# A change to a kernel

A Trainium2 kernel in raw Bass. Each change is traced through the code before it is run; then its result is given, and at the end why.

## The inputs

From the reference program:

~~~python
D_MODEL = 1024
BATCH = 1
SEQ = 1024
DEPTH = 1
DEC_BATCH = 8
DEC_SEQ = 4
PAST_LEN = 512
PAGE_SIZE = 128
N_BRANCH = 4
BRANCH_W = D_MODEL // 4
H_A = 4
HD_A = BRANCH_W // H_A
Q_BLOCK = 128
SB_BIAS_INIT = -8.0
H_B = 4
DK_B = BRANCH_W // H_B
DV_B = BRANCH_W // H_B
CHUNK_B = 64
W_C = BRANCH_W
H_C = 4
CONV_C = 4
RG_C = 8.0
W_D = BRANCH_W
POOL_WINDOWS = (2, 4, 8, 16)
POOL_G = len(POOL_WINDOWS)
POOL_HIST = max(POOL_WINDOWS) - 1
D_FF = 2816
CONV_F = 3
D_PLE = 256
EPS = 1e-6
IN_SIZES = (BRANCH_W,) * 10 + (N_BRANCH * D_MODEL,)
F32 = jnp.float32
kernel_name = 'hybrid_sb_hgrn2_rglru_pool_decoder_step'
~~~

The reference program's inputs, by name, type and shape:

~~~text
x_prompt: float32 [1, 1024, 1024]
x_sample: float32 [8, 4, 1024]
cache_k: float32 [1, 40, 128, 4, 64]
cache_v: float32 [1, 40, 128, 4, 64]
state_hgrn: float32 [1, 8, 4, 64, 64]
state_rglru_h: float32 [1, 8, 256]
state_rglru_conv: float32 [1, 8, 3, 256]
state_pool: float32 [1, 8, 15, 256]
state_ffn_conv: float32 [1, 8, 2, 5632]
page_table: int32 [8, 4]
p_prompt: float32 [1, 1, 1024, 256]
p_sample: float32 [1, 8, 4, 256]
norm_mix: float32 [1, 1024]
w_in: float32 [1, 1024, 6656]
q_norm: float32 [1, 64]
k_norm: float32 [1, 64]
sb_bias: float32 [1, 4]
lb_logits: float32 [1, 256]
hgrn_norm: float32 [1, 64]
conv_c_w: float32 [1, 4, 256]
conv_c_b: float32 [1, 256]
w_rg_a: float32 [1, 4, 64, 64]
b_rg_a: float32 [1, 256]
w_rg_x: float32 [1, 4, 64, 64]
b_rg_x: float32 [1, 256]
lam: float32 [1, 256]
w_pool: float32 [1, 4, 64, 64]
pool_scale: float32 [1, 256]
w_branch: float32 [1, 4, 256, 1024]
w_out: float32 [1, 1024, 1024]
norm_ffn: float32 [1, 1024]
w_up: float32 [1, 1024, 5632]
conv_f_w: float32 [1, 3, 5632]
conv_f_b: float32 [1, 5632]
w_down: float32 [1, 2816, 1024]
norm_ple: float32 [1, 1024]
w_ple_gate: float32 [1, 1024, 1024]
w_ple: float32 [1, 256, 1024]
~~~

## The kernel

This version passes the check below. Parts that the changes do not touch are left out, as marked.

~~~python
from contextlib import ExitStack
import numpy as np
import concourse.bass as bass
from concourse import mybir
F32 = mybir.dt.float32
F32R = mybir.dt.float32r
I32 = mybir.dt.int32
ALU = mybir.AluOpType
ACT = mybir.ActivationFunctionType
ds = bass.ds
P = 128
D = 1024
SEQ = 1024
DB, DL = 8, 4
NS = DB * DL
T = SEQ + NS
KD = D // P
# ... lines 18 to 22 left out
FF = 2816
NF = FF // P
DPLE = 256
KP = DPLE // P
# ... lines 27 to 29 left out
SPAN = T // 3
SPANS = tuple((g * SPAN, SPAN) for g in range(3))
HIST = 15
EXT = HIST + SEQ + DB * (HIST + DL)
XD, GC, GB, QA = range(8, 16, 2)
# ... lines 35 to 42 left out
def table(*entries):
    at, n = {}, 0
    for name, width in entries:
        at[name] = n
# ... lines 47 to 55 left out
LATE = 8 - EARLY
UP = KD // 2
PLE = UP + NF
DOWN_BANKS = (0, 1, 2, 6, 7, 3, 4, 5)
PIECES = 3 * KD
# ... lines 61 to 66 left out
SPLITS = ZB + FILLS
MLO, ULO = SPLITS, SPLITS + 4 * LATE
# ... lines 69 to 72 left out
ITEMS = 4 * NCH + 1
# ... lines 74 to 83 left out
def parts(place):
    first = 0
# ... lines 86 to 90 left out
assert sum(n for _, n in PLACES) == 3 * FILLS
# ... lines 92 to 98 left out
class Link:
    def __init__(self, eng, sem):
        self.eng, self.sem, self.base, self.n = eng, sem, 0, 0
    def __call__(self, *inss):
        for ins in inss:
# ... lines 104 to 106 left out
    def rounds(self, times, body):
        first = self.n
        body(0)
        per = self.n - first
        with self.eng.Fori(1, times) as i:
            self.base, self.n = i * per, first
            body(i)
            assert self.n == first + per
        self.base, self.n = 0, first + times * per
def rounds(eng, times, body):
    body(0)
    with eng.Fori(1, times) as i:
        body(i)
def wait_prior(eng, sem, value):
    if not isinstance(value, int) or value > 0:
        eng.wait_ge(sem, value)
def program(nc, a, o):
    with ExitStack() as ctx:
        def sb(name, shape, dt=F32):
            return ctx.enter_context(nc.sbuf_tensor(name, shape, dt))
        sems = {}
        def S(name):
            if name not in sems:
                sems[name] = ctx.enter_context(nc.semaphore(name))
            return sems[name]
# ... lines 132 to 135 left out
        fpar = sb("fpar", [P, NF, 8])
        small = sb("small", [P, 96])
        pt = sb("pt", [1, DB * PAGES], I32)
        arena_at = -(-nc.sbuf_base // 32) * 32
        H = sb("H", [P, KD, T])
        BIG = sb("BIG", [P, 16 * T + NR])
        assert nc.sbuf_base == arena_at + 4 * (24 * T + NR)
        FH = sb("FH", [P, NF, 2, DB, 2])
        FO = sb("FO", [P, NF, 2, 18])
        Z = BIG[:, 0:16 * T].rearrange("p (c t) -> p c t", c=16)
        R0 = 16 * T
        ps = [ctx.enter_context(nc.psum_tensor(f"ps{s}", [P, 1536], F32)) for s in range(2)]
        pst = [ctx.enter_context(nc.psum_tensor(f"pst{s}", [P, 512], F32)) for s in range(2)]
        gates = nc.dram_tensor("gates", (FILLS, P, T), F32, kind="Internal").ap()
        spill = nc.dram_tensor("spill", (2, P, 2, T), F32, kind="Internal").ap()
        def rounded(name, word, *shape):
            at = arena_at + 4 * (8 * T + word)
            return nc.alloc_sbuf_tensor_at(name, [P, *shape], F32R, offset=at, align_bytes=32)[:]
        def pc(name, j=0, n=1):
            return par[:, PAR[name] + j:PAR[name] + j + n]
        def cc(name, n=P, j=0, p=P):
            return con[0:p, CON[name] + j:CON[name] + j + n]
        class Region:
            def __init__(self, at=0):
                self.at = R0 + at
            def take(self, *shape):
                n = 1
                for s in shape:
                    n *= s
                v = BIG[:, self.at:self.at + n]
                self.at += n
                assert self.at <= R0 + NR, self.at - R0
                names = "abcd"[:len(shape)]
                if len(shape) > 1:
                    v = v.rearrange(f"p ({' '.join(names)}) -> p {' '.join(names)}",
                                    **{x: s for x, s in zip(names, shape)})
                return v
        RING_AT = 16096
        GST_AT = RING_AT + 6 * KD * P
        Hu = Z[:, 0:KD, :]
        xs = Region().take(KD, T)
# ... lines 177 to 193 left out
        FB = r.take(2, T)
        QB = r.take(2, T)
# ... lines 196 to 223 left out
        wTs, wTn = FOf[:, 0:PAST], FOf[0:NS, PAST:PAST + P]
# ... lines 225 to 229 left out
        r = Region()
        MIX = r.take(KD, T)
        at = RING_AT - 5 * T - 2 * KD * P
        assert at >= KD * T
        r = Region(at)
        early = r.take(EARLY, T)
        SIG = r.take(2, T)
        mwb = r.take(2, 4, 2, P)
        assert r.at == R0 + RING_AT
        uraw = r.take(2, KD, P)
        Uh = rounded("Uh", r.at, 2, KD, P)
# ... lines 241 to 259 stand in the diff
            return ps[s].rearrange("p (g t) -> p g t", g=3)[:, :, 0:SPAN]
        def spans(x):
            return (x.rearrange("p o (g t) -> p (o g) t", g=3) if len(x.shape) == 3 else
                    x.rearrange("p (g t) -> p g t", g=3))
        def m_slot(u):
            return u % 2 if u < EARLY else 1
        block = ctx.enter_context(nc.Block())
        @block.sync
        def _(sp):
            sp.dma_start(zw[:, 0], a["wz"][0]).then_inc(S("zk_in0"), 16)
            sp.dma_start(par[:], a["par"]).then_inc(S("params_in"), 16)
            for k in range(KD):
                sp.dma_start(xs[:, k, :], a["x"][k]).then_inc(S(f"x_in{X_SEMS[k]}"), 16)
                if k == KD - 3:
                    sp.dma_start(con[:], a["con"]).then_inc(S(f"x_in{X_SEMS[-1]}"), 16)
# ... lines 275 to 283 left out
            sp.dma_start(fpar[:], a["fpar"]).then_inc(S("tables_in"), 16)
            sp.dma_start(FH[:], a["fhist"]).then_inc(S("tables_in"), 16)
# ... lines 286 to 296 left out
            def z_wait(user):
                sp.wait_ge(S(f"z_free{USERS.index(user) % 2}"), USERS.index(user) // 2 + 1)
# ... lines 299 to 415 left out
            with sp.Fori(1, 4) as i:
                tiles(i, lambda half: outer("wo", i, half))
                for q in range(2):
                    sp.wait_ge(S(f"x_in{q}"), i * 16 + 16)
                    sp.dma_start(X[:, ds(i * 2 + q, 1), :], a["x"][ds(i * 2 + q, 1)].rearrange("o p t -> p o t"))\
                        .then_inc(S(f"x_in{q}"), 16)
            up_weights(0)
            up_weights(1)
            sp.wait_ge(S("n2_h"), 8)
            sp.dma_start(draw, a["wd"][0]).then_inc(S("d_in"), 16)
            with sp.Fori(1, 11) as i:
                up_weights(i * 2)
                sp.wait_ge(S("d_lo"), i)
                sp.dma_start(draw, a["wd"][ds(i, 1)].rearrange("o p k d m -> (o p) k d m")).then_inc(S("d_in"), 16)
# ... lines 430 to 433 left out
            sp.wait_ge(S("d_lo"), NF // 2)
            sp.dma_start(draw, a["wpl"]).then_inc(S("d_in"), 16)
            sp.wait_ge(S("g_ready"), NF)
            sp.dma_start(V, a["pe"]).then_inc(S("pe_in"), 16)
            sp.wait_ge(S("d_added"), 11 * PIECES)
# ... lines 439 to 445 left out
        def _(pe):
            def dense(out, w, rhs, kk, first=True, last=True):
                ins = None
                for k in range(kk):
                    for g, (t0, n) in enumerate(SPANS):
                        ins = nc.tensor.matmul(psb(3 * out + g), w[:, k], rhs[:, k, t0:t0 + n],
                                               start=first and k == 0, stop=last and k == kk - 1)
                return ins
            def whole(out, w, rhs, first=True, last=True):
                for g, (t0, n) in enumerate(SPANS):
                    ins = nc.tensor.matmul(psb(3 * out + g), w, rhs[:, t0:t0 + n], start=first, stop=last)
                return ins
            def fill(p, halves=(0, 1)):
                u, part = divmod(p, 3)
                if 0 in halves:
                    if part == 0:
                        pe.wait_ge(S("w_lo"), ZB + u + 1)
                    if fill_before(p):
                        pe.wait_ge(S("gate_out"), fill_before(p))
                for k in range(4 * halves[0], 4 * halves[-1] + 4):
                    for w, x in ((Uh, Hh), (Uh, Hl), (Ul, Hh)):
                        ins = nc.tensor.matmul(psb(fill_bank(p)), w[:, u % 2, k], x[:, k, part * PART:part * PART + PART],
# ... lines 468 to 482 stand in the diff
                    pe.wait_ge(S("n1_ss"), 8)
                    for g, (t0, n) in enumerate(SPANS):
                        if g == 2:
                            pe.wait_ge(S("n1_ln"), 1)
                        nc.tensor.matmul(pst[g % 2][:, 0:n], cc("mean"), SS[:, t0:t0 + n], start=True, stop=True)\
                            .then_inc(S("norm_sum"), 1)
# ... lines 489 to 493 left out
                    if s or k == KD - 1:
                        ins.then_inc(S("zc_done"), 1)
            def slot_of(user):
                n = USERS.index(user)
                pe.wait_ge(S(f"z_free{n % 2}"), n // 2)
                return n % 2
# ... lines 500 to 506 stand in the diff
                whole(slot_of(user), w, x).then_inc(S("cd_done"), 1)
            def turned_v(n, x):
                for g in range(3):
                    m = 3 * n + g
                    if m >= 2:
                        pe.wait_ge(S("vt_free"), m - 1)
                    for c in range(4 * g, min(4 * g + 4, NCH + 1)):
                        w = P if c < NCH else NS
                        ins = nc.tensor.transpose(pst[m % 2][0:w, (c % 4) * P:(c % 4) * P + P], x[:, c * P:c * P + w],
                                                  cc("ident"))
                    ins.then_inc(S("vt_done"), 1)
            for k in range(KD):
                pe.wait_ge(S("h_lo"), k + 1)
                for s in range(2):
                    if k == 0:
                        slot_of(("XD0", "XD1")[s])
                        pe.wait_ge(S("w_lo"), s + 1)
# ... lines 524 to 719 left out
            for s in range(ITEMS + 2):
# ... lines 721 to 732 left out
                ahead = head_of(s + 2) if s + 2 < ITEMS else None
# ... lines 734 to 747 left out
            pe.sem_inc(S("as_pv"), 1)
            pe.wait_ge(S("as_out"), 3)
            for e in range(2):
                for i in range(2):
                    ins = nc.tensor.transpose(pst[0][:, (2 * e + i) * P:(2 * e + i) * P + P],
                                              osb[:, e * HW + i * P:e * HW + i * P + P], cc("ident"))
            ins.then_inc(S("as_pv"), 1)
            pe.wait_ge(S("a_over"), 2)
            def m_round(i):
                for u in range(8):
# ... lines 758 to 760 left out
                    if u == 4:
                        pe.wait_ge(S("mb_in"), i * 16 + 16)
                    if u >= EARLY:
                        v = u - EARLY
                        pe.wait_ge(S("w_lo"), i * LATE + (MLO + v + 1))
                        if v == 0:
# ... lines 767 to 773 stand in the diff
                        wait_prior(pe, S("m_pfree"), i * 8 + (u - 1))
                    if u >= EARLY or u == 1:
                        wait_prior(pe, S("m_pfree"), i * 8 + (u if u > 1 else 0))
                    if isinstance(i, int) and u == 2:
                        pe.wait_ge(S("c_rows"), 32)
                    if isinstance(i, int) and u == 3:
                        pe.wait_ge(S("d_rows"), 32)
                    dense(m_slot(u), mwb[:, q, n], Z[:, BRANCH_AT[n]:BRANCH_AT[n] + 2, :], 2)\
# ... lines 782 to 803 stand in the diff
                    elif n == 0:
# ... lines 805 to 858 stand in the diff
            link = Link(act, S("act_chain"))
            def rstd(src, dst):
                link(nc.scalar.activation(spans(dst), src, ACT.Ln, bias=epsc))
                return nc.scalar.activation(dst, dst, ACT.Exp, scale=-0.5)
            epsc = small[:, 90:91]
            act.wait_ge(S("lam_steps"), 1)
            for k in range(KD):
                act.wait_ge(S(f"x_in{X_SEMS[k]}"), X_COUNTS[k])
                if k >= 2:
                    act.wait_ge(S("n1_ss"), k - 1)
                nc.scalar.activation(SQ[:, k % 2], xs[:, k, :], ACT.Square).then_inc(S("n1_sq"), 1)
            act.preload_act_table_set("natural_log_exp_and_others")
            for g, (t0, n) in enumerate(SPANS):
                act.wait_ge(S("norm_sum"), g + 1)
                nc.scalar.activation(RS[:, t0:t0 + n], pst[g % 2][:, 0:n], ACT.Ln, bias=epsc).then_inc(S("n1_ln"), 1)
            act.wait_ge(S("n1_ln"), 3)
            nc.scalar.activation(RS, RS, ACT.Exp, scale=-0.5).then_inc(S("norm_rs"), 1)
            act.wait_ge(S("lam_steps"), 2)
            nc.scalar.activation(small[:, 4:6], small[:, 2:4], ACT.Exp, scale=-1.0).then_inc(S("c_exp"), 1)
            for k in range(KD):
                if k == 2:
                    for i in range(2):
                        act.wait_ge(S("zc_done"), KD + i)
                        nc.scalar.activation(spans(XC[:, i]), slab(i), ACT.Copy).then_inc(S(f"z_free{i}"), 1)
                act.wait_ge(S("h_n"), k + 1)
                nc.scalar.activation(Hh[:, k], xs[:, k, :], ACT.Copy).then_inc(S("h_hi"), 1)
            def z_out(user, dst):
                act.wait_ge(S("z_done"), RING.index(user) + 1)
                nc.scalar.activation(spans(dst), slab(USERS.index(user) % 2), ACT.Copy)\
                    .then_inc(S(f"z_free{USERS.index(user) % 2}"), 1)
            def z_wait(user):
                act.wait_ge(S(f"z_free{USERS.index(user) % 2}"), USERS.index(user) // 2 + 1)
            def rates(i):
                if i:
                    act.wait_ge(S("c_scanned"), i)
                for g, (dst, bias) in enumerate(((cR, "b_rg_a"), (cI, "b_rg_x"))):
                    act.wait_ge(S("cd_done"), (1, 5)[i] + g)
                    nc.scalar.activation(spans(dst), slab(g), ACT.Sigmoid, bias=pc(bias, i)).then_inc(S(f"z_free{g}"), 1)
                for g in range(2):
                    z_wait(f"C{i}{g}")
            def decay(i):
                link(nc.scalar.activation(cA, cR, ACT.Exp, scale=small[:, 20 + i:21 + i]))
                nc.scalar.activation(cB, cA, ACT.Square).then_inc(S("c_a"), 1)
                nc.scalar.activation(cR, cR, ACT.Tanh, scale=small[:, 22 + i:23 + i]).then_inc(S("c_a"), 1)
# ... lines 903 to 908 left out
            def turned_v(n):
                for g in range(3):
                    m = 3 * n + g
                    act.wait_ge(S("vt_done"), m + 1)
                    j, t0, nt, w = (n + 2) % 4, 4 * g, (4, 4, 1)[g], (P, P, NS)[g]
# ... lines 914 to 1057 left out
            def turned(s):
                n = head_of(s)
                for g in range(TURNS[s], TURNS[s + 1]):
# ... lines 1061 to 1069 left out
                    nc.scalar.activation(dst, src, ACT.Copy).then_inc(S("a_tfree"), 1)
            for s in range(ITEMS + 3):
# ... lines 1072 to 1075 left out
                if s == SAMPLE_AT + DB + 3:
                    act.wait_ge(S("as_sc"), 1)
                    nc.scalar.activation(sc[:, 0:PAST], ps[0][:, 512:512 + PAST], ACT.Copy).then_inc(S("as_out"), 1)
# ... lines 1079 to 1083 left out
            nc.scalar.activation(osb, ps[0][:, 0:512], ACT.Copy).then_inc(S("as_out"), 1)
            def late_high(i, v):
                act.wait_ge(S(f"uw_in{v % 2}"), i * (16 * LATES[v % 2]) + 16 * (v // 2 + 2))
                nc.scalar.activation(Uh[:, v % 2], uraw[:, v % 2], ACT.Copy).then_inc(S("late_hi"), 1)
            def m_round(i, last=False):
                for u in range(8):
                    if u < EARLY:
                        act.wait_ge(S(f"early_in{min(u, 1)}"), i * 16 + 16)
                    else:
                        act.wait_ge(S("m_gate"), i * LATE + (u - EARLY + 1))
# ... lines 1094 to 1099 left out
                if not last:
# ... lines 1101 to 1106 left out
            rounds(act, 3, m_round)
            m_round(3, True)
            def tile_high(r, half):
                act.wait_ge(S(f"uw_in{half}"), r * 16 + 16 * (4 * LATES[half] + 2))
                nc.scalar.activation(Uh[:, half], uraw[:, half], ACT.Copy).then_inc(S("late_hi"), 1)
            tile_high(0, 0)
            for k in range(KD):
                if k == 2:
# ... lines 1115 to 1136 stand in the diff
                    c = i * 2 + q
# ... lines 1138 to 1158 stand in the diff
                        if q == 1 and half == 0:
# ... lines 1160 to 1168 stand in the diff
            act.preload_act_table_set("natural_log_exp_and_others")
            for q in range(2):
# ... lines 1171 to 1178 stand in the diff
            for q in range(2):
# ... lines 1180 to 1199 stand in the diff
            rounds(act, 3, p_round)
            p_round(3, True)
        @block.vector
        def _(dve):
            v = nc.vector
            link = Link(dve, S("dve_chain"))
            v.memset(small[:, 90:91], EPS).then_inc(S("lam_steps"), 1)
            dve.wait_ge(S("params_in"), 16)
            for k in range(KD):
                dve.wait_ge(S(f"x_in{X_SEMS[k]}"), X_COUNTS[k])
                v.tensor_scalar(Hu[:, k, :], xs[:, k, :], pc("norm_mix", k), None, ALU.mult).then_inc(S("n1_x"), 1)
# ... lines 1211 to 1213 left out
                else:
                    dve.wait_ge(S("n1_ss"), k)
                    v.tensor_tensor(SS, SS, SQ[:, k % 2], ALU.add).then_inc(S("n1_ss"), 1)
# ... lines 1217 to 1219 left out
            dve.wait_ge(S("norm_rs"), 1)
            dve.wait_ge(S("n1_x"), KD)
            def h_norm(k):
                v.tensor_tensor(xs[:, k, :], Hu[:, k, :], RS, ALU.mult).then_inc(S("h_n"), 1)
            def h_low(k):
                dve.wait_ge(S("h_hi"), k + 1)
                dve.wait_ge(S("zc_done"), k + 1 if k < KD - 1 else KD + 1)
                v.tensor_tensor(Hl[:, k], xs[:, k, :], Hh[:, k].bitcast(F32), ALU.subtract).then_inc(S("h_lo"), 1)
# ... lines 1228 to 1251 left out
            for i in range(2):
# ... lines 1253 to 1257 left out
                ys = y[:, SEQ:T].rearrange("p (b t) -> p b t", b=DB)
# ... lines 1259 to 1316 left out
            for i in range(2):
                kk, qq, gg = FB[:, i], QB[:, i], Z[:, GB + i, :]
# ... lines 1319 to 1422 left out
            rs = nrs
# ... lines 1424 to 1476 left out
            dve.sem_inc(S("a_over"), 2)
            def mixed_low(k):
                dve.wait_ge(S("mix_hi"), k + 1)
                v.tensor_tensor(Ml[:, k], MIX[:, k], Hh[:, k].bitcast(F32), ALU.subtract).then_inc(S("mix_lo"), 1)
            def m_round(i, last=False):
                for q in range(2):
                    for n in range(4):
# ... lines 1484 to 1493 left out
                        if n == 0:
                            dve.sem_inc(S("m_added"), 1)
                        elif n < 3:
                            v.tensor_tensor(ACC, ACC, sig, ALU.add).then_inc(S("m_added"), 1)
                            dve.wait_ge(S("m_added"), i * 8 + (u + 1))
                        else:
                            c = i * 2 + q
                            dst = MIX[:, c:c + 1, :] if isinstance(i, int) else MIX[:, ds(c, 1), :]
                            v.tensor_tensor(dst, ACC.rearrange("p (o t) -> p o t", o=1),
                                            sig.rearrange("p (o t) -> p o t", o=1), ALU.add)\
                                .then_inc(S("m_added"), 1)
                            dve.wait_ge(S("m_added"), i * 8 + (u + 1))
                            dve.sem_inc(S("mix_ready"), 1)
            rounds(dve, 3, m_round)
# ... lines 1508 to 1541 stand in the diff
            dve.wait_ge(S("tables_in"), 64)
            def u_round(i):
                for q in range(2):
# ... lines 1545 to 1597 stand in the diff
                    wait_prior(dve, S(f"y_out{q}"), i * 16)
                    x = X[:, c:c + 1, :] if isinstance(i, int) else X[:, ds(c, 1), :]
                    v.tensor_tensor(yout[:, q:q + 1, :], x, sigp[:, q:q + 1, :], ALU.add).then_inc(S("y_ready"), 1)
            rounds(dve, 4, p_round)
        @block.gpsimd
        def _(pool):
            def split(r_):
# ... lines 1605 to 1614 left out
                nc.gpsimd.tensor_copy(Uh[:, s_], uraw[:, s_]).then_inc(S("w_hi"), 1)
                pool.wait_ge(S("w_hi"), r_ + 1)
                nc.gpsimd.tensor_tensor(Ul[:, s_], uraw[:, s_], Uh[:, s_].bitcast(F32), ALU.subtract)\
                    .then_inc(S("w_lo"), 1)
                if r_ + 2 < ZB + FILLS:
                    pool.wait_ge(S("w_lo"), r_ + 1)
# ... lines 1621 to 1624 left out
            def late_low(n, v):
                pool.wait_ge(S("late_hi"), n)
                nc.gpsimd.tensor_tensor(Ul[:, v % 2], uraw[:, v % 2], Uh[:, v % 2].bitcast(F32), ALU.subtract)\
                    .then_inc(S("w_lo"), 1)
# ... lines 1629 to 1632 left out
            def tile_low(r, half):
                pool.wait_ge(S("late_hi"), r * 2 + (4 * LATE + half + 1))
                nc.gpsimd.tensor_tensor(Ul[:, half], uraw[:, half], Uh[:, half].bitcast(F32), ALU.subtract)\
                    .then_inc(S("w_lo"), 1)
# ... lines 1637 to 1660 left out
                    nc.gpsimd.tensor_tensor(Gl, V, Gh.bitcast(F32), ALU.subtract).then_inc(S("g_ready"), 1)
# ... lines 1662 to 1705 left out
def kernel(**inputs):
# ... lines 1707 to 1740 left out
    fpar = np.concatenate([cw, x["conv_f_b"][0].reshape(1, 2, NF, P)], 0).transpose(3, 2, 1, 0).reshape(P, NF, 8)
    fhist = x["state_ffn_conv"][0].reshape(DB, 2, 2, NF, P).transpose(4, 3, 2, 0, 1)
# ... lines 1743 to 1767 left out
    ins = {k[3:]: nc.dram_tensor(k, v.shape, mybir.dt.from_np(v.dtype), kind="ExternalInput").ap()
           for k, v in arrays.items()}
# ... lines 1770 to 1777 left out
    fo = g["ffn_out"].transpose(3, 2, 1, 0).reshape(18, 2 * FF)
# ... lines 1779 to 1791 left out
~~~

## The check

Each version is built for the chip and then run in the instruction-level simulator with its race detector on. The run must end, and the outputs must be finite and agree with the reference within bounds. A version can fail by a data race, a semaphore race, a deadlock, NaN or inf, wrong values, a read of memory that it has not written, or a refusal by the build. The simulator fills memory that was never written with NaN and refuses most reads of bytes that still belong to an earlier tile.

## Change 1, to the kernel above

~~~diff
--- before.py
+++ after.py
@@ -241,19 +241,35 @@
         Ul = rounded("Ul", r.at + 2 * KD * P, 2, KD, P)
         ACC = Region(r.at - R0 + 4 * KD * P).take(T)
         Hh, Hl = rounded("Hh", -8 * T, KD, T), rounded("Hl", 0, KD, T)
-        X = Z[:, 0:KD, :]
-        r = Region(at)
-        r.take(2, KD, P)
-        nSQ, nSS, nRS, ntmp = r.take(T), r.take(T), r.take(T), r.take(2, T)
+        X, raw = Z[:, 0:KD, :], Z[:, KD:2 * KD, :]
         Ml = rounded("Ml", R0, KD, T)
         Fl = rounded("Fl", 8 * T, KD, T)
+        Nh = rounded("Nh", R0 + KD * T, KD - 1, T)
+        Nh7 = rounded("Nh7", R0 + RING_AT + 6 * KD * P, T)
+        assert KD * T + (KD - 1) * T <= RING_AT
+        def nh(c):
+            return Nh[:, c] if c < KD - 1 else Nh7
+        nSS, nSQ, nSQ7 = ACC, raw[:, KD - 1], Region().take(T)
+        class Spare:
+            def __init__(self):
+                self.at = 0
+            def take(self, *shape):
+                n = 1
+                for s in shape:
+                    n *= s
+                v = H[:].rearrange("p k t -> p (k t)")[:, self.at:self.at + n]
+                self.at += n
+                assert self.at <= KD * T
+                names = "abcd"[:len(shape)]
+                return v if len(shape) == 1 else v.rearrange(f"p ({' '.join(names)}) -> p {' '.join(names)}",
+                                                             **{x: s for x, s in zip(names, shape)})
         Gh, Gl = rounded("Gh", R0, 2, T), rounded("Gl", R0 + 2 * T, 2, T)
         Dh, Dl = rounded("Dh", R0 + 4 * T, 2, KD, P), rounded("Dl", R0 + 4 * T + 2 * KD * P, 2, KD, P)
         assert 4 * T + 4 * KD * P <= at
-        draw = Region(at).take(2, KD, P)
-        V = Region(at + 2 * KD * P).take(2, T)
-        dSQ, dSS, dRS = ntmp[:, 0], ntmp[:, 1], nRS
-        sigp, yout = V, Region(at + 2 * KD * P + 2 * T).take(2, T)
+        sp_ = Spare()
+        draw, V, Y, nRS, dSQ = sp_.take(2, KD, P), sp_.take(2, T), sp_.take(2, T), sp_.take(T), sp_.take(T)
+        dSS, sigp, yout = Y[:, 1], V, Y
+        fhist = small[:, 0:32]
         def psb(b):
             return ps[b // 3][:, (b % 3) * 512:(b % 3) * 512 + SPAN] if b < 6 else pst[b - 6][:, 0:SPAN]
         def slab(s):
@@ -468,15 +484,20 @@
                                                start=(k == 0 and w is Uh and x is Hh), stop=(k == KD - 1 and w is Ul))
                 if 1 in halves:
                     ins.then_inc(S("gate_done"), 1)
-            def dense3(out, w, x, kk, ready=None):
+            def dense3(out, w, x, kk, ready=None, between=None):
                 for k in range(kk):
                     if ready is not None:
                         pe.wait_ge(S(ready[0]), ready[1] + k + 1)
                     for wp, xp in ((0, 0), (0, 1), (1, 0)):
                         for g, (t0, n) in enumerate(SPANS):
-                            ins = nc.tensor.matmul(psb(3 * out + g), w[wp][:, k], x[xp][:, k, t0:t0 + n],
+                            ins = nc.tensor.matmul(psb(3 * out + g), w[wp][:, k], x[xp][k][:, t0:t0 + n],
                                                    start=(k == 0 and wp == xp), stop=(k == kk - 1 and wp == 1))
+                    if between is not None and k == between[0]:
+                        between[1]()
                 return ins
+            def chunks(x):
+                return [x[:, k] for k in range(x.shape[1])]
+            normed_x = ([nh(k) for k in range(KD)], chunks(Fl))
             for k in range(KD):
                 if k == KD - 2:
                     pe.wait_ge(S(f"x_in{X_SEMS[-1]}"), X_COUNTS[-1])
@@ -500,7 +521,7 @@
             def block_z(user):
                 r = RING.index(user)
                 pe.wait_ge(S("w_lo"), r + 1)
-                dense3(slot_of(user), (Uh[:, r % 2], Ul[:, r % 2]), (Hh, Hl), KD)\
+                dense3(slot_of(user), (Uh[:, r % 2], Ul[:, r % 2]), (chunks(Hh), chunks(Hl)), KD)\
                     .then_inc(S("z_done"), 1)
             def unit(user, w, x, ready):
                 pe.wait_ge(S("cd_ready"), ready)
@@ -767,7 +788,7 @@
                             pe.wait_ge(S("m_pfree"), i * 8 + EARLY)
                         else:
                             pe.wait_ge(S("m_sig"), i * 8 + u)
-                        dense3(0, (Uh[:, v % 2], Ul[:, v % 2]), (Hh, Hl), KD).then_inc(S("m_gate"), 1)
+                        dense3(0, (Uh[:, v % 2], Ul[:, v % 2]), (chunks(Hh), chunks(Hl)), KD).then_inc(S("m_gate"), 1)
                     elif u == 0:
                         wait_prior(pe, S("m_sig"), i * 8)
                     else:
@@ -782,22 +803,24 @@
                         .then_inc(S("m_proj"), 1)
             rounds(pe, 4, m_round)
             pe.wait_ge(S("m_sig"), 32)
-            def o_round(i):
-                for q in range(2):
-                    pe.wait_ge(S("w_lo"), i * 2 + (ULO + q + 1))
-                    if q or not isinstance(i, int):
-                        wait_prior(pe, S("r_added"), i * 2 + (q - 1) if not isinstance(i, int) else 0)
-                    dense3(q, (Uh[:, q], Ul[:, q]), (Hh, Ml), KD,
-                           ("mix_lo", 0) if q == 0 and isinstance(i, int) else None).then_inc(S(f"u_done{q}"), 1)
-            rounds(pe, 4, o_round)
-            pe.wait_ge(S("r_ss"), 8)
-            whole(0, cc("mean"), nSS).then_inc(S("norm_sum"), 1)
-            pe.wait_ge(S("norm_rs"), 2)
+            for c in range(KD):
+                q = c % 2
+                pe.wait_ge(S("w_lo"), ULO + c + 1)
+                if c >= 2:
+                    pe.wait_ge(S("r_added"), c - 1)
+                dense3(q, (Uh[:, q], Ul[:, q]), (chunks(Hh), chunks(Ml)), KD, ("mix_lo", 0) if c == 0 else None)\
+                    .then_inc(S(f"u_done{q}"), 1)
+            pe.wait_ge(S("r_added"), KD - 1)
+            pe.wait_ge(S("r_ss"), KD - 1)
+            whole(0, cc("mean"), nSS, last=False).then_inc(S("norm_sum"), 1)
+            def last_square():
+                pe.wait_ge(S("r_sq"), KD)
+                whole(0, cc("mean"), nSQ7, first=False).then_inc(S("norm_sum"), 1)
             def down(i):
                 pe.wait_ge(S("d_lo"), i + 1)
-                freed = (i * 2 + 3) if not isinstance(i, int) or i < 10 else 22
-                for n in range(PIECES):
-                    d, (t0, m) = n // 3, SPANS[n % 3]
+                last = isinstance(i, int) and i == 10
+                freed = 22 if last else (i * 2 + 3)
+                def start(n):
                     b = DOWN_BANKS[n % 8]
                     if n >= 8:
                         pe.wait_ge(S("d_added"), i * PIECES + (n - 7))
@@ -805,54 +828,80 @@
                         pe.wait_ge(S("u_free0"), freed)
                     elif b == 3:
                         pe.wait_ge(S("u_free1"), freed)
-                    for k in range(2):
-                        if n == 0:
-                            pe.wait_ge(S("g_ready"), i * 2 + (k + 1))
-                        for w, x in ((Dh, Gh), (Dh, Gl), (Dl, Gh)):
-                            ins = nc.tensor.matmul(psb(b), w[:, k, d], x[:, k, t0:t0 + m],
-                                                   start=(k == 0 and w is Dh and x is Gh), stop=(k == 1 and w is Dl))
-                    ins.then_inc(S("d_done"), 1)
+                def half(n, k):
+                    d, (t0, m) = n // 3, SPANS[n % 3]
+                    b = DOWN_BANKS[n % 8]
+                    if n == 0:
+                        pe.wait_ge(S("g_ready"), i * 2 + (k + 1))
+                    for w, x in ((Dh, Gh), (Dh, Gl), (Dl, Gh)):
+                        ins = nc.tensor.matmul(psb(b), w[:, k, d], x[:, k, t0:t0 + m],
+                                               start=(k == 0 and w is Dh and x is Gh), stop=(k == 1 and w is Dl))
+                    if k == 1:
+                        ins.then_inc(S("d_done"), 1)
+                ahead = 8 if last else 0
+                for n in range(ahead):
+                    start(n)
+                    half(n, 0)
+                for n in range(ahead):
+                    half(n, 1)
+                for n in range(ahead, PIECES):
+                    start(n)
+                    half(n, 0)
+                    half(n, 1)
             def u_round(i):
                 first = isinstance(i, int) and i == 0
                 for q in range(2):
                     for half in range(2):
                         pe.wait_ge(S("w_lo"), i * 4 + (ULO + 2 * UP + 2 * q + half + 1))
-                        if q == 0:
-                            wait_prior(pe, S(f"u_free{half}"), i * 2)
+                        if first and q == 0:
+                            if half == 0:
+                                pe.wait_ge(S("r_added"), KD)
+                            else:
+                                pe.wait_ge(S("n1_ln"), 4)
+                        elif q == 0:
+                            pe.wait_ge(S(f"u_free{half}"), i * 2)
                         elif first:
-                            pe.wait_ge(S(f"u_free{half}"), 1)
+                            pe.wait_ge(S(f"u_free{1 - half}"), 1)
                         else:
                             last = max(n for n in range(PIECES) if DOWN_BANKS[n % 8] // 3 == half)
                             pe.wait_ge(S("d_added"), i * PIECES + (last + 1 - PIECES))
-                        dense3(half, (Uh[:, half], Ul[:, half]), (Hh, Fl), KD,
-                               ("n2_h", 0) if first and q == half == 0 else None).then_inc(S(f"u_done{half}"), 1)
+                        first_block = first and q == half == 0
+                        dense3(1 - half if first and q == 0 else half, (Uh[:, half], Ul[:, half]), normed_x, KD,
+                               ("n2_h", 0) if first_block else None, (5, last_square) if first_block else None)\
+                            .then_inc(S(f"u_done{half}"), 1)
                     if q == 0 and not first:
                         down(i - 1)
             rounds(pe, 11, u_round)
             down(10)
-            pe.wait_ge(S("r_ss"), 15)
-            whole(0, cc("mean"), dSS, last=False)
-            pe.wait_ge(S("r_sq"), 16)
-            whole(0, cc("mean"), dSQ, first=False).then_inc(S("norm_sum"), 1)
-            pe.wait_ge(S("norm_rs"), 3)
-            pe.wait_ge(S("g_ready"), NF + 1)
+            def final_sums():
+                pe.wait_ge(S("d_added"), 11 * PIECES)
+                pe.wait_ge(S("r_ss"), 2 * KD - 2)
+                pe.wait_ge(S("r_sq"), 2 * KD)
+                for g, (t0, n) in enumerate(SPANS):
+                    if g == 2:
+                        pe.wait_ge(S("n1_ln"), 5)
+                    nc.tensor.matmul(pst[g % 2][:, 0:n], cc("mean"), dSS[:, t0:t0 + n], start=True, stop=False)
+                    nc.tensor.matmul(pst[g % 2][:, 0:n], cc("mean"), dSQ[:, t0:t0 + n], start=False, stop=True)\
+                        .then_inc(S("norm_sum"), 1)
             def embedding(i, q):
                 pe.wait_ge(S("d_lo"), i * 2 + (NF // 2 + q + 1))
                 if q or not isinstance(i, int):
                     pe.wait_ge(S("p_efree"), i * 2 + q)
-                dense3(1, (Dh[:, :, q], Dl[:, :, q]), (Gh, Gl), KP).then_inc(S(f"u_done{q}"), 1)
+                else:
+                    pe.wait_ge(S("g_ready"), NF + 1)
+                dense3(1, (Dh[:, :, q], Dl[:, :, q]), (chunks(Gh), chunks(Gl)), KP).then_inc(S(f"u_done{q}"), 1)
             def p_round(i):
                 first = isinstance(i, int)
                 for q in range(2):
-                    if first and q == 0:
-                        embedding(i, q)
                     pe.wait_ge(S("w_lo"), i * 2 + (ULO + 2 * PLE + q + 1))
                     if q or not first:
                         pe.wait_ge(S("p_gfree"), i * 2 + q)
-                    dense3(0, (Uh[:, q], Ul[:, q]), (Hh, Fl), KD, ("n2_h", KD) if first and q == 0 else None)\
-                        .then_inc(S("p_gate"), 1)
-                    if q or not first:
-                        embedding(i, q)
+                    first_block = first and q == 0
+                    if first_block:
+                        pe.wait_ge(S("d_added"), 10 * PIECES + 19)
+                    dense3(0, (Uh[:, q], Ul[:, q]), normed_x, KD, ("n2_h", KD) if first_block else None,
+                           (KD - 1, final_sums) if first_block else None).then_inc(S("p_gate"), 1)
+                    embedding(i, q)
             rounds(pe, 4, p_round)
         @block.scalar
         def _(act):
@@ -1115,22 +1164,27 @@
                     tile_high(0, 1)
                 act.wait_ge(S("mix_ready"), k + 1)
                 nc.scalar.activation(Hh[:, k], MIX[:, k], ACT.Copy).then_inc(S("mix_hi"), 1)
-            def o_squares(i):
-                for q in range(2):
-                    act.wait_ge(S(f"u_done{q}"), i + 1)
-                    tile_high(i + 1, q)
-                    act.wait_ge(S("r_added"), i * 2 + (q + 1))
-                    src = X[:, i * 2 + q:i * 2 + q + 1, :] if isinstance(i, int) else X[:, ds(i * 2 + q, 1), :]
-                    wait_prior(act, S("r_ss"), i * 2 + q)
-                    nc.scalar.activation(nSQ.rearrange("p (o t) -> p o t", o=1), src, ACT.Square)\
-                        .then_inc(S("r_sq"), 1)
-            rounds(act, 4, o_squares)
+            def spread(c, scale, done):
+                link(nc.scalar.activation(raw[:, c], X[:, c], ACT.Copy, scale=pc(scale, c)))
+                if done == 0 and c == KD - 1:
+                    act.wait_ge(S("norm_sum"), 4)
+                nc.scalar.activation(nh(c), raw[:, c], ACT.Copy).then_inc(S("n_hi"), 1)
+            for c in range(KD):
+                q = c % 2
+                act.wait_ge(S(f"u_done{q}"), c // 2 + 1)
+                if c < KD - 1:
+                    tile_high(c // 2 + 1, q)
+                act.wait_ge(S("r_added"), c + 1)
+                if c:
+                    act.wait_ge(S("r_ss"), c)
+                spread(c, "norm_ffn", 0)
+                nc.scalar.activation(nSQ if c < KD - 1 else nSQ7, X[:, c], ACT.Square).then_inc(S("r_sq"), 1)
             act.preload_act_table_set("natural_log_exp_and_others")
-            act.wait_ge(S("norm_sum"), 4)
-            rstd(slab(0), nRS).then_inc(S("norm_rs"), 1)
-            for k in range(KD):
-                act.wait_ge(S("split_raw"), k + 1)
-                nc.scalar.activation(Hh[:, k], ntmp[:, k % 2], ACT.Copy).then_inc(S("split_hi"), 1)
+            tile_high(UP, 1)
+            act.wait_ge(S("norm_sum"), 5)
+            link(nc.scalar.activation(spans(nRS), slab(0), ACT.Ln, bias=epsc))
+            act.sem_inc(S("n1_ln"), 1)
+            nc.scalar.activation(nRS, nRS, ACT.Exp, scale=-0.5).then_inc(S("norm_rs"), 1)
             act.wait_ge(S("tables_in"), 64)
             def u_round(i, last=False):
                 def at(x, q):
@@ -1138,21 +1192,23 @@
                     return x[:, c:c + 1] if isinstance(i, int) else x[:, ds(c, 1)]
                 for q in range(2):
                     for half in range(2):
-                        act.wait_ge(S(f"u_done{half}"), i * 2 + (UP + q + 1))
+                        act.wait_ge(S(f"u_free{half}"), i * 2 + (q + 1))
                         if half == 0:
                             if q or not isinstance(i, int) or i:
                                 act.wait_ge(S("g_ready"), i * 2 + q)
                             fp = small[:, 64:72]
-                            link(nc.scalar.activation(fp.rearrange("p (o e) -> p o e", o=1), at(fpar, q), ACT.Copy))
-                        src = slab(half)
-                        nc.scalar.activation(spans(V[:, half]), src, ACT.Identity, scale=fp[:, 4 * half + 2:4 * half + 3],
+                            link(nc.scalar.activation(fp.rearrange("p (o e) -> p o e", o=1), at(fpar, q), ACT.Copy),
+                                 nc.scalar.activation(fhist.rearrange("p (o e) -> p o e", o=1),
+                                                      at(FH[:].rearrange("p c h b t -> p c (h b t)"), q), ACT.Copy))
+                        src = Y[:, half]
+                        nc.scalar.activation(V[:, half], src, ACT.Identity, scale=fp[:, 4 * half + 2:4 * half + 3],
                                              bias=fp[:, 4 * half + 3:4 * half + 4]).then_inc(S("u_tap"), 1)
                         fo = at(FO, q)[:, :, half, :]
-                        nc.scalar.activation(fo[:, :, 0:2], src[:, 2:3, SPAN - NS - 2:SPAN - NS],
+                        nc.scalar.activation(fo[:, :, 0:2], src[:, SEQ - 2:SEQ].rearrange("p (o e) -> p o e", o=1),
                                              ACT.Copy).then_inc(S(f"u_read{half}"), 1)
                         nc.scalar.activation(
                             fo[:, :, 2:18].rearrange("p o (b e) -> p (o b) e", b=DB),
-                            src[:, 2, SPAN - NS:SPAN].rearrange("p (b t) -> p b t", b=DB)[:, :, 2:4], ACT.Copy)\
+                            src[:, SEQ:T].rearrange("p (b t) -> p b t", b=DB)[:, :, 2:4], ACT.Copy)\
                             .then_inc(S(f"u_read{half}"), 1)
                         if not (last and q):
                             tile_high(i * 2 + (UP + q + 1), half)
@@ -1160,9 +1216,9 @@
                             act.wait_ge(S("d_in"), i * 16 + 16)
                             wait_prior(act, S("d_done"), i * PIECES)
                             nc.scalar.activation(Dh, draw, ACT.Copy).then_inc(S("d_hi"), 1)
-                    act.wait_ge(S("u_free0"), i * 2 + (q + 1))
+                    act.wait_ge(S("u_tapped"), i * 2 + (q + 1))
                     nc.scalar.activation(V[:, 0], V[:, 0], ACT.Gelu_apprx_tanh).then_inc(S("u_gelu"), 1)
-                    act.wait_ge(S("split_raw"), i * 2 + (KD + q + 1))
+                    act.wait_ge(S("split_raw"), i * 2 + (q + 1))
                     nc.scalar.activation(Gh[:, q], V[:, 0], ACT.Copy).then_inc(S("split_hi"), 1)
             link.rounds(10, u_round)
             u_round(10, True)
@@ -1171,8 +1227,9 @@
                 tile_high(PLE, q)
             for d in range(KD):
                 act.wait_ge(S("d_added"), 10 * PIECES + 3 * (d + 1))
+                spread(d, "norm_ple", KD)
                 if d:
-                    act.wait_ge(S("r_ss"), 8 + d)
+                    act.wait_ge(S("r_ss"), KD - 1 + d)
                 nc.scalar.activation(dSQ, X[:, d, :], ACT.Square).then_inc(S("r_sq"), 1)
             act.wait_ge(S("d_in"), 16 * (NF // 2 + 1))
             act.wait_ge(S("d_done"), 11 * PIECES)
@@ -1180,20 +1237,20 @@
                 nc.scalar.activation(Dh[:, :, q:q + 1], draw[:, :, q:q + 1], ACT.Copy).then_inc(S("d_hi"), 1)
             act.wait_ge(S("pe_in"), 16)
             nc.scalar.activation(Gh, V, ACT.Copy).then_inc(S("mix_hi"), 1)
-            act.wait_ge(S("norm_sum"), 5)
-            rstd(slab(0), dRS).then_inc(S("norm_rs"), 1)
-            for k in range(KD):
-                act.wait_ge(S("split_raw"), NF + KD + k + 1)
-                nc.scalar.activation(Hh[:, k], ntmp[:, k % 2], ACT.Copy).then_inc(S("split_hi"), 1)
+            for g, (t0, n) in enumerate(SPANS):
+                act.wait_ge(S("norm_sum"), 6 + g)
+                nc.scalar.activation(nRS[:, t0:t0 + n], pst[g % 2][:, 0:n], ACT.Ln, bias=epsc).then_inc(S("n1_ln"), 1)
+            act.wait_ge(S("n1_ln"), 7)
+            nc.scalar.activation(nRS, nRS, ACT.Exp, scale=-0.5).then_inc(S("norm_rs"), 1)
             def p_round(i, last=False):
                 for q in range(2):
                     act.wait_ge(S("p_gate"), i * 2 + (q + 1))
-                    if not isinstance(i, int) or i:
-                        act.wait_ge(S("y_ready"), i * 2 + (q - 1))
-                    nc.scalar.activation(spans(sigp[:, q]), slab(0), ACT.Sigmoid).then_inc(S("p_gfree"), 1)
                     if not last:
                         act.wait_ge(S(f"uw_in{q}"), i * 16 + 16 * (4 * LATES[q] + PLE + 3))
                         nc.scalar.activation(Uh[:, q], uraw[:, q], ACT.Copy).then_inc(S("late_hi"), 1)
+                    act.wait_ge(S("p_gfree"), i * 2 + (q + 1))
+                    nc.scalar.activation(sigp[:, q], sigp[:, q], ACT.Sigmoid).then_inc(S("p_sig"), 1)
+                    if not last:
                         act.wait_ge(S(f"u_done{q}"), i + (PLE + 1))
                         src = draw[:, :, q + 2:q + 3] if isinstance(i, int) else draw[:, :, ds(i * 2 + (q + 2), 1)]
                         nc.scalar.activation(Dh[:, :, q:q + 1], src, ACT.Copy).then_inc(S("d_hi"), 1)
@@ -1508,34 +1565,22 @@
             m_round(3, True)
             for k in range(2, KD):
                 mixed_low(k)
-            link(v.memset(nSS, 0.0))
-            def o_round(i):
-                for q in range(2):
-                    c = i * 2 + q
-                    x = X[:, c:c + 1, :] if isinstance(i, int) else X[:, ds(c, 1), :]
-                    dve.wait_ge(S(f"x_in{q}"), i * 16 + 32)
-                    dve.wait_ge(S(f"u_done{q}"), i + 1)
-                    v.tensor_tensor(spans(x), spans(x), slab(q), ALU.add)\
-                        .then_inc(S("r_added"), 1)
-                    dve.wait_ge(S("r_sq"), i * 2 + (q + 1))
-                    v.tensor_tensor(nSS, nSS, nSQ, ALU.add).then_inc(S("r_ss"), 1)
-                    dve.wait_ge(S("r_ss"), i * 2 + (q + 1))
-            rounds(dve, 4, o_round)
-            dve.wait_ge(S("norm_rs"), 2)
-            def normed(scale, rs, chunks, splits):
-                def raw(k):
-                    if k >= 2:
-                        dve.wait_ge(S("n2_h"), chunks + k - 1)
-                    v.scalar_tensor_tensor(ntmp[:, k % 2], X[:, k, :], pc(scale, k), rs, ALU.mult, ALU.mult)\
-                        .then_inc(S("split_raw"), 1)
-                raw(0)
-                for k in range(KD):
-                    if k < KD - 1:
-                        raw(k + 1)
-                    dve.wait_ge(S("split_hi"), splits + k + 1)
-                    v.tensor_tensor(Fl[:, k], ntmp[:, k % 2], Hh[:, k].bitcast(F32), ALU.subtract)\
-                        .then_inc(S("n2_h"), 1)
-            normed("norm_ffn", nRS, 0, 0)
+            def low(c, done):
+                dve.wait_ge(S("n_hi"), done + c + 1)
+                v.tensor_tensor(Fl[:, c], raw[:, c], nh(c).bitcast(F32), ALU.subtract).then_inc(S("n2_h"), 1)
+            for c in range(KD):
+                q = c % 2
+                dve.wait_ge(S(f"x_in{q}"), 16 * (c // 2) + 32)
+                dve.wait_ge(S(f"u_done{q}"), c // 2 + 1)
+                v.tensor_tensor(spans(X[:, c]), spans(X[:, c]), slab(q), ALU.add).then_inc(S("r_added"), 1)
+                low(c, 0)
+                if c < KD - 1:
+                    dve.wait_ge(S("r_sq"), c + 1)
+                    if c == 0:
+                        v.tensor_copy(nSS, nSQ).then_inc(S("r_ss"), 1)
+                    else:
+                        dve.wait_ge(S("r_ss"), c)
+                        v.tensor_tensor(nSS, nSS, nSQ, ALU.add).then_inc(S("r_ss"), 1)
             def add_down(n):
                 x = X[:, n // 3, (n % 3) * SPAN:(n % 3) * SPAN + SPAN]
                 v.tensor_tensor(x, x, psb(DOWN_BANKS[n % 8]), ALU.add).then_inc(S("d_added"), 1)
@@ -1545,53 +1590,65 @@
                     c = i * 2 + q
                     fp = small[:, 64:72]
                     for half in range(2):
+                        dve.wait_ge(S(f"u_done{half}"), i * 2 + (UP + q + 1))
+                        if q or not isinstance(i, int):
+                            dve.wait_ge(S(f"u_read{half}"), i * 4 + 2 * q)
+                        elif half == 0:
+                            dve.wait_ge(S("norm_rs"), 2)
+                        y, x = V[:, half], Y[:, half]
+                        v.tensor_tensor(spans(x), slab(1 - half if isinstance(i, int) and q == 0 else half), spans(nRS),
+                                        ALU.mult).then_inc(S(f"u_free{half}"), 1)
                         dve.wait_ge(S("u_tap"), i * 4 + (2 * q + half + 1))
-                        dve.wait_ge(S(f"u_read{half}"), i * 4 + (2 * q + 2))
-                        y, x = V[:, half], slab(half)
                         w0, w1 = fp[:, 4 * half:4 * half + 1], fp[:, 4 * half + 1:4 * half + 2]
-                        ys = y[:, SEQ:T].rearrange("p (b t) -> p b t", b=DB)
-                        xs = x[:, 2, SPAN - NS:SPAN].rearrange("p (b t) -> p b t", b=DB)
+                        ys, xs = y[:, SEQ:T].rearrange("p (b t) -> p b t", b=DB), x[:, SEQ:T].rearrange("p (b t) -> p b t", b=DB)
+                        fh = fhist.rearrange("p (h b t) -> p h b t", h=2, b=DB)[:, half]
                         def tap(w, back):
-                            y2 = y[:, back:back + 2 * SPAN].rearrange("p (g t) -> p g t", g=2)
-                            ye = y[:, back + 2 * SPAN:SEQ]
-                            return (v.scalar_tensor_tensor(y2, x[:, 0:2, :], w, y2, ALU.mult, ALU.add),
-                                    v.scalar_tensor_tensor(ye, x[:, 2, 0:SPAN - NS - back], w, ye, ALU.mult, ALU.add))
-                        fh = (FH[:, c, half] if isinstance(i, int) else
-                              FH[:, ds(c, 1), half].rearrange("p o b t -> p (o b) t"))
-                        link(*tap(w1, 1),
+                            return v.scalar_tensor_tensor(y[:, back:SEQ], x[:, 0:SEQ - back], w, y[:, back:SEQ], ALU.mult,
+                                                          ALU.add)
+                        link(tap(w1, 1),
                              v.scalar_tensor_tensor(ys[:, :, 1:], xs[:, :, 0:3], w1, ys[:, :, 1:], ALU.mult, ALU.add),
                              v.scalar_tensor_tensor(ys[:, :, 0:1], fh[:, :, 1:2], w1, ys[:, :, 0:1], ALU.mult,
                                                     ALU.add))
-                        link(*tap(w0, 2),
+                        link(tap(w0, 2),
                              v.scalar_tensor_tensor(ys[:, :, 2:], xs[:, :, 0:2], w0, ys[:, :, 2:], ALU.mult, ALU.add),
                              v.scalar_tensor_tensor(ys[:, :, 0:2], fh, w0, ys[:, :, 0:2], ALU.mult, ALU.add))
-                        dve.sem_inc(S(f"u_free{half}"), 1)
+                        if half == 0:
+                            dve.sem_inc(S("u_tapped"), 1)
                     if q == 0 and not isinstance(i, int):
                         for n in range(PIECES):
                             dve.wait_ge(S("d_done"), i * PIECES + (n + 1 - PIECES))
                             add_down(n)
                     dve.wait_ge(S("u_gelu"), i * 2 + (q + 1))
                     v.tensor_tensor(V[:, 0], V[:, 0], V[:, 1], ALU.mult).then_inc(S("split_raw"), 1)
-                    dve.wait_ge(S("split_hi"), i * 2 + (KD + q + 1))
+                    dve.wait_ge(S("split_hi"), i * 2 + (q + 1))
                     v.tensor_tensor(Gl[:, q], V[:, 0], Gh[:, q].bitcast(F32), ALU.subtract)\
                         .then_inc(S("g_ready"), 1)
             link.rounds(11, u_round)
-            link(v.memset(dSS, 0.0))
+            def square_sum(d):
+                dve.wait_ge(S("r_sq"), KD + d + 1)
+                if d == 0:
+                    v.tensor_copy(dSS, dSQ).then_inc(S("r_ss"), 1)
+                else:
+                    dve.wait_ge(S("r_ss"), KD - 1 + d)
+                    v.tensor_tensor(dSS, dSS, dSQ, ALU.add).then_inc(S("r_ss"), 1)
+            dve.wait_ge(S("u_read1"), 44)
             for d in range(KD):
                 for n in range(3 * d, 3 * d + 3):
                     dve.wait_ge(S("d_done"), 10 * PIECES + n + 1)
                     add_down(n)
-                if d < KD - 1:
-                    dve.wait_ge(S("r_sq"), 8 + d + 1)
-                    if d:
-                        dve.wait_ge(S("r_ss"), 8 + d)
-                    v.tensor_tensor(dSS, dSS, dSQ, ALU.add).then_inc(S("r_ss"), 1)
-            dve.wait_ge(S("norm_rs"), 3)
-            normed("norm_ple", dRS, KD, NF + KD)
+                if d:
+                    low(d - 1, KD)
+                    square_sum(d - 1)
+            low(KD - 1, KD)
             def p_round(i):
                 for q in range(2):
                     c = i * 2 + q
-                    dve.wait_ge(S("p_gfree"), i * 2 + (q + 1))
+                    if isinstance(i, int) and q == 0:
+                        dve.wait_ge(S("g_ready"), NF + 1)
+                        dve.wait_ge(S("norm_rs"), 3)
+                    dve.wait_ge(S("p_gate"), i * 2 + (q + 1))
+                    v.tensor_tensor(spans(sigp[:, q]), slab(0), spans(nRS), ALU.mult).then_inc(S("p_gfree"), 1)
+                    dve.wait_ge(S("p_sig"), i * 2 + (q + 1))
                     dve.wait_ge(S(f"u_done{q}"), i + (PLE + 1))
                     v.tensor_tensor(spans(sigp[:, q]), spans(sigp[:, q]), slab(1), ALU.mult).then_inc(S("p_efree"), 1)
                     dve.wait_ge(S("p_efree"), i * 2 + (q + 1))
~~~

### Trace

1. Diff, hunk by hunk.
- Layout: adds `Nh`, `Nh7`, `raw`, `nSQ7`, `Spare` (over `H`) and `fhist`; moves `draw`, `V`, `Y`, `nRS`, `dSQ`.
- PE: `dense3` takes chunk lists and a `between` hook. The wo loop is unrolled, the mean is split in two, and the first up blocks swap slabs. `down(10)` runs half a piece ahead; `final_sums` uses pst.
- ACT: `spread`, `n_hi`, RS through `n1_ln`, `fhist` copies, and in-place sigmoid with `p_sig`.
- DVE: `low`, multiplies by `nRS` after the matmuls, `u_tapped`, `square_sum`.

2. Layout in words, T=1056. `at` = 16096-5280-2048 = 8768. `Nh` covers R0+8448 to R0+15840, below `uraw` at R0+16096. `Dh`/`Dl` end at R0+4224+4096 = R0+8320, below `Nh`. `Nh7` starts at R0+22240. `uraw`, `Uh` and `Ul` take 6144 words from 16096, so `ACC` also starts at R0+22240: `Nh7`, `ACC` and `nSS` are the same bytes. `Spare` takes 2048+6·1056 = 8384 of 8448.

3. Does `Nh7` destroy `nSS` before the mean is taken? `spread(7)` waits `norm_sum` 4. The first norm gave 3, and `whole(0, cc("mean"), nSS, last=False)` gives one more. It runs after `r_ss` 7, the last write of `nSS`. Closed.

4. `nSQ` is `raw[:, 7]`. For c≥1 ACT waits `r_ss` c before its square, so DVE has read the previous one; c=7 waits `r_ss` 7 before writing `raw[7]`. `nSQ7` lies on `Ml[0]`; ACT has waited `u_done1` 4, after the last wo matmul. `Gh` reuses it only after ACT waited `norm_sum` 5, given by the matmul that reads it.

5. Is `H` still read as `Hh` when `Spare` is written? `draw` is loaded after `n2_h` 8, which `low(7)` gives after `u_done1` 4. `nRS` is written by ACT after that value; `Y` waits `norm_rs` 2; `V` follows `u_free`. All come after the last `Hh` read.

6. Split mean: slab 0 is opened with `start`, and the first up block goes to `1 - half` = slab 1, after `r_added` 8. At k=5 `last_square` waits `r_sq` 8 and adds with start=False. No `first_mm` reaches those three banks between, as the Trainium skill's PSUM page requires. Could it deadlock? PE has passed `n2_h` 6 and given `norm_sum` 4; ACT can finish c=7 with nothing later from PE. `tile_high(UP, 1)` comes after c=7 but is needed only by the second block. No cycle.

7. Slab turns, round 0. q=0 half=1 writes slab 0 after `n1_ln` 4, incremented after the linked Ln. q=1 half 0 writes slab 0 after `u_free1` 1, half 1 writes slab 1 after `u_free0` 1; DVE reads `slab(1 - half)` for q=0. Round 1, q=0 waits `u_free` 2. Round 10, q=1 waits `d_added` for the slab's last piece: 22 slots into slab 0 or 24 for slab 1 at most. `DOWN_BANKS` gives n=18 and n=23, so values 19 and 24 above the base. Consistent.

8. u_round counters. `u_done{half}` has 4 from wo, so UP+1 = 5 is the first up block. `u_read` adds two per block: q=1 of round 0 waits 2, round 1 q=0 waits 4, the end 44. The tap read of `Y` by ACT is covered by `u_tap`. `V`, `fp` and `fhist` are rewritten after `g_ready`, by when DVE has used them. `split_raw` and `split_hi` lost their eight normed increments, and their waits lost KD. Gelu waits `u_tapped`, issued after the second linked tap has completed.

9. `fhist` is [P, 32], (h b t); `FH` is grouped in the same order. The FO sources are columns 1022..1023 and the sample part of `Y`: same shapes as before. The norm scale is applied before the matmul and `nRS`, which varies only by token, after it; the product is the same, and `Y` is the full value before the convolution. Whether old users of `small[:, 0:32]` are all finished lies partly in lines left out; the printed ones belong to the C branch, long done.

10. `down(10)`: eight first halves go to eight distinct banks; `start(0)` and `start(5)` wait `u_free` 22. `half(0, 1)` waits `g_ready` 22. Each bank holds one open group. Pieces 8..23 wait `d_added`. DVE starts its adds after `u_read1` 44, so `dSS = Y[:, 1]` is free.

11. PLE sums. `r_ss` starts at 7; `square_sum(0)` makes 8, and ACT d=1 waits KD-1+1 = 8. Seven sums end at 14 = 2·KD-2; `r_sq` ends at 16. `low(d - 1, KD)` waits `n_hi` 8+d, whose source needs `d_added` 240+3d, already given. `spread` overwrites `raw` and `Nh` only after all up blocks, through `u_free` 22.

12. First gate block: slab 0's last down piece is n=18, wait 240+19. `final_sums` waits 264 before touching pst; g=2 reuses pst[0] after `n1_ln` 5, which ACT gives after `norm_sum` 6. ACT gets there through `d_done` 264, `d_in` and `pe_in`, none of which waits on the gate block. `.then_inc(S("p_gate"), 1)` lands on the dense matmul although later instructions are already emitted; the tap `link` calls attach increments the same way, after several instructions exist. The embedding then has slab 1 free.

13. `sigp` is `V`. DVE waits `g_ready` 23, after pool has read `V`, and `norm_rs` 3. The removed ACT wait on `y_ready` raises a question: can the new `sigp[q]` be written before the old is read by the `yout` add? Both are now DVE instructions, two blocks apart, and between them DVE waits `p_sig` and `p_efree` of the other q, set by instructions behind the add on an engine queue that is strict FIFO. ACT rewrites in place after `p_gfree`. Closed.

14. Operands: `spans(nRS)` with one slab is a single PSUM input. ACT Copy with `pc(scale, c)` is a per-partition scale, and the Trainium skill's ScalarE page gives ACTIVATE a [P,1] scale. ACT's u_round makes the same number of links in every trip, as `Link.rounds` asserts.

15. Weighing: no printed line leaves an access unordered or a count unreachable. The riskiest new access is `Nh7` over `nSS`, closed by `act.wait_ge(S("norm_sum"), 4)`. The remainder of doubt lies in omitted sync and pool lines. The forecast is a pass.

Verdict before the run: it passes the check (chance of passing: 77 in 100).

### Result

The version passed the check. It also gave the right result on a Trainium2 chip.

## Why change 1 passed

A near version failed with a data race:

~~~text
PsumBankConflict: PSUM bank conflict (core 0): PE WRITE(ps0) and the earlier DVE READ(ps0) both use PSUM bank 0, partitions 0-31, and nothing orders them: the earlier instruction is DVE instruction #1124 and engine PE is only synchronized with DVE instructions through #1123.
Prior Instruction I-10660 : DVE TensorTensor wait:S[d_done]>=257 out=[dt.float32@BIG_set+5632:[[40328, 128], [1, 352]]] in=[dt.float32@BIG_set+5632:[[40328, 128], [1, 352]], dt.float32@ps0_set:[[1536, 128], [1, 352]]] op=AluOpType.add  update:S[d_added]++1
[cut]
~~~

From that version to this one:

~~~diff
--- before.py
+++ after.py
@@ -898,4 +898,6 @@
                         pe.wait_ge(S("p_gfree"), i * 2 + q)
                     first_block = first and q == 0
+                    if first_block:
+                        pe.wait_ge(S("d_added"), 10 * PIECES + 19)
                     dense3(0, (Uh[:, q], Ul[:, q]), normed_x, KD, ("n2_h", KD) if first_block else None,
                            (KD - 1, final_sums) if first_block else None).then_inc(S("p_gate"), 1)
~~~

The near version breaks at the first gate block of the PLE stage. Its `dense3(0, …)` writes slab 0, banks 0 to 2, while DVE may still be adding the last `down(10)` pieces out of them. `DOWN_BANKS` puts n=16, 17 and 18 in those banks.

In the near version, the newest `d_added` wait before that block belonged to piece 23: `i * PIECES + (n - 7)` = 256, which covers adds only through n=15. The `n2_h` wait of 9 comes from `low(0, KD)`, earlier still. The message names exactly the next add: `d_done` >= 257 is n=16, output word 5632 = 5·1056+352, DVE #1124, with PE synchronized only through #1123.

The rule comes from the message, and the Trainium skill's PSUM page agrees: two engines on one bank and quadrant must be ordered. This version adds `pe.wait_ge(S("d_added"), 10 * PIECES + 19)` = 259, after n=18's add, so all three banks are read out. pst and slab 1 are held by `final_sums`, which waits `d_added` 264.

Before the change, DVE gave the block's `n2_h` values in `normed`, after all its adds. The near version on a chip: not run.

The trace in hindsight. The forecast was right. Step 1 lists `Y` among the moved buffers; the diff adds it. Step 12 decided it: n=18 and the wait 240+19 close exactly the near version's fault, though step 15 ranked `Nh7` over `nSS` as riskier. Step 5, "written by ACT after that value", holds for `u_done1` 4, which ACT awaits at c=7, but not for `n2_h` 8: ACT awaits `norm_sum` 5, which needs `n2_h` 6 and `r_sq` 8; either way the write comes after the wo matmuls. Step 7, "22 slots into slab 0": the wait is 19 above the base. Step 13, "set by instructions behind the add on an engine queue": `p_sig` is incremented by ACT, after DVE's `p_gfree`. Step 9's `small[:, 0:32]` users and step 15's sync and pool lines rested on left-out code; the result settles them for the version run.

To carry over. When a matmul block is moved ahead of the end of an earlier stage's PSUM evacuation, find the last piece in each bank it writes and check that the writer waits for that piece's read, not merely for the newest count the earlier loop happened to await.
